# A change to a kernel

A Trainium2 kernel in raw Bass. Each change is traced through the code before it is run; then its result is given, and at the end why.

## The inputs

From the reference program:

~~~python
D_MODEL = 1024
BATCH = 1
SEQ = 1024
DEPTH = 1
GRID_W = 64
CTX_LEN = 256
HEAD_DIM = 64
A_HEADS = 8
A_KV_HEADS = 2
A_WINDOW = 128
A_BLOCK = 128
B_HEADS = 8
NA_MAX_KH = 8
NA_KW = 16
NA_ROW_BLOCK = 2
A_WIDTH = A_HEADS * HEAD_DIM
A_KV_WIDTH = A_KV_HEADS * HEAD_DIM
B_WIDTH = B_HEADS * HEAD_DIM
MIX_WIDTH = A_WIDTH + B_WIDTH
IN_COLS = A_WIDTH + 2 * A_KV_WIDTH + 3 * B_WIDTH
FFN_HIDDEN = -(-8 * D_MODEL // (3 * 256)) * 256
N_MOD = 6
ROPE_BASE = 10000.0
EPS = 1e-6
CHUNK = 64
N_MIXERS = 4
GLA_HEADS = 4
GLA_DK = (D_MODEL // 2) // GLA_HEADS
GLA_DV = D_MODEL // GLA_HEADS
GLA_GATE_RANK = 16
GLA_TAU = 16.0
GLA_IN = 2 * GLA_HEADS * GLA_DK + 2 * GLA_HEADS * GLA_DV + GLA_GATE_RANK
POOL_WINDOWS = (2, 4, 8, 16)
POOL_GROUPS = len(POOL_WINDOWS)
POOL_GW = D_MODEL // POOL_GROUPS
SSD_DINNER = 2 * D_MODEL
SSD_HEADDIM = 64
SSD_HEADS = SSD_DINNER // SSD_HEADDIM
SSD_GROUPS = 4
SSD_HPG = SSD_HEADS // SSD_GROUPS
SSD_STATE = 128
SSD_CONV = 4
SB_HEADS = 16
def setup_inputs(seed=0):
    out = dict(first_inputs(seed))
    for name, value in second_inputs(seed + 1).items():
        if name != "x":
            out[name + "_2"] = value
    return out
def setup_inputs(seed=0):
    import zlib
    import numpy as np
    out = dict(_drawn_inputs(seed))
    spreads = {}
    factors = {'norm1_g': 3.813,
     'qn_a': 8.0,
     'kn_a': 8.0,
     'sink_a': 8.0,
     'qn_b': 8.0,
     'kn_b': 8.0,
     'rpb_b': 8.0,
     'on_a': 3.027,
     'on_b': 3.03,
     'ffn_norm_w_2': 4.519,
     'final_norm_w_2': 2.851,
     'gla_norm_w_2': 5.305,
     'ffn_conv_b_2': 4.504}
    for name, (base, spread) in spreads.items():
        noise = np.random.default_rng([zlib.crc32(name.encode()), seed]).standard_normal(out[name].shape)
        drawn = base * np.exp(spread * noise) if base else spread * noise
        out[name] = __import__('jax').numpy.asarray(drawn.astype(out[name].dtype))
    for name, factor in factors.items():
        out[name] = (out[name] * factor).astype(out[name].dtype)
    return out
~~~

## The kernel

This version passes the check below. Parts that the changes do not touch are left out, as marked.

~~~python
from contextlib import ExitStack
import numpy as np
import concourse.bass as bass
from concourse import mybir
F = mybir.dt.float32
R = mybir.dt.float32r
BF = mybir.dt.bfloat16
ALU = mybir.AluOpType
ACT = mybir.ActivationFunctionType
AX = mybir.AxisListType.X
KB = 1024
BIG = 1.0e30
C_ID, C_ONE, C_BLK, C_PERM, C_SUF, C_DV, C_ML, C_MR = [128 * i for i in range(8)]
C_IND = 1024
C_EPS = 1026
C_N = 1032
# ... lines 17 to 30 left out
DNG = [4, 2, 4, 4, 4, 4]
# ... lines 32 to 51 left out
        self.sem, self.at, self.n = sem, {}, 0
    def mark(self, event):
        self.n += 1
        assert self.at.setdefault(event, self.n) == self.n, event
        return self.sem, 1
# ... lines 57 to 90 left out
def slab_of(kind, m=0):
    return PLAN.index((kind, m))
def slab_src(T, s):
    kind, m = PLAN[s]
    return T["w_" + kind][m], 1024
def load_src(T, f, r):
# ... lines 97 to 99 left out
    k0, k = sum(DNG[:g]), DNG[g]
    return T["w_d" + f[1]][m][:, 128 * k0:128 * (k0 + k)], 128 * k
UNITS = [("k", 0, True)] + [("k", m, False) for m in range(4)] + [("q", m, True) for m in range(4)]
UNITS += [("v", m, False) for m in range(5)] + [("q", m, False) for m in range(4)]
NU = len(UNITS)
# ... lines 105 to 113 left out
ITEMS = []
for _n, (_kind, _h, _p) in enumerate(HEADS):
    for _b in range(8):
        if _kind == "a":
            _b0, _b1 = max(_b - 1, 0), min(_b + 1, 7)
            ITEMS.append((_n, _kind, _h, _p, _b, 128 * _b0, 128 * (_b1 - _b0 + 1)))
        else:
            ITEMS.append((_n, _kind, _h, _p, _b, B_START[_b], B_SIZE[_b]))
NI = len(ITEMS)
def scan_steps(x):
    return [(x // 2, 8 * (x % 2) + c) for c in range(8)] if 0 <= x < 8 else []
LAST_HALF = [1 if 256 + _it[6] > 512 else 0 for _it in ITEMS]
# ... lines 126 to 132 left out
def build(nc, T, out):
    o = 16512
    def at(name, off, shape, dt):
        return nc.alloc_sbuf_tensor_at(name, shape, dt, offset=off)
    cst = at("cst", o, [128, C_N], F); o += C_N * 4
# ... lines 138 to 156 left out
    AH = o
# ... lines 158 to 167 left out
    part_at = {"b11": V + 60 * KB, "b21": V + 76 * KB, "t2": V + 92 * KB, "t3": AH, "t1": AH + 16 * KB,
               "b22": AH + 32 * KB, "t4": AH + 48 * KB}
# ... lines 170 to 175 left out
    cu4 = at("cu4", V + 36 * KB, [128, 2, 512], F)
    cu2 = at("cu2", V + 40 * KB, [128, 2, 512], F)
    ID = cst[:, C_ID:C_ID + 128]
    EPS = cst[:, C_EPS:C_EPS + 1]
    ONE = cst[:, C_ONE:C_ONE + 128]
    P_QB, P_KA, P_KB, P_V = U, U + 16 * KB, U + 21 * KB, U + 41 * KB
    P_QA, P_CS = U + 66 * KB, U + 82 * KB
    P_SQ, P_RS, P_RP = U + 90 * KB, U + 95 * KB, U + 100 * KB
    mpe = at("mpe", AH, [128, NPM, 1024], F)
    mtl = at("mtl", AH + 32 * KB, [128, 8, 1024], F)
    crow = at("crow", U + 31 * KB, [128, 2, 1024], F)
    mjk = at("mjk", U + 100 * KB, [128, 1024], F)
    hch = at("hch", U, [128, 8, 256], R)
    hcl = at("hcl", U + 8 * KB, [128, 8, 256], R)
    qb = at("qb", P_QB, [128, 4, 1024], F)
    ka = at("ka", P_KA, [128, 1280], F)
    kb = at("kb", P_KB, [128, 4, 1280], F)
    vv = at("vv", P_V, [128, 10, 640], F)
    qa = at("qa", P_QA, [128, 4, 1024], F)
    cs = at("cs", P_CS, [128, 2, 1024], F)
    sq = at("sq", P_SQ, [128, 1280], F)
    rs = at("rs", P_RS, [128, 1280], F)
    rp = at("rp", P_RP, [128, 1024], F)
    vt = at("vt", P_RS, [128, 1280], F)
    rsq = at("rsq", P_CS, [128, 1024], F)
    rsl = at("rsl", A_W + 4 * KB, [128, 1024], F)
    xw = at("xw", P_V, [128, 8, 1280], F)
    xq = at("xq", P_KA, [128, 3, 1280], F)
    pp = at("pp", AH, [128, 3, 896], F)
    pt = at("pt", AH + 11 * KB, [128, 2, 2, 7, 128], R)
    qs = [at(f"qs{z}", a, [128, 1024], R) for z, a in enumerate([A_W, AH + 25 * KB])]
    qx = at("qx", A_W + 8 * KB, [128, 1024], R)
# ... lines 208 to 214 stand in the diff
    cb = at("cb", P_V, [128, 1024], F)
    mr = at("mr", P_V + 4 * KB, [128, 3, 1024], F)
    oa = at("oa", P_CS, [128, 8, 512], F)
    ob = at("ob", P_QA, [128, 8, 512], F)
    xt = at("xt", U, [128, 8, 1024], F)
    x2 = at("x2", U + 32 * KB, [128, 1024], F)
    sqt = at("sqt", U + 36 * KB, [128, 2, 1024], F)
    rs2 = at("rs2", U + 32 * KB, [128, 1024], F)
    tt_ = at("tt_", U + 48 * KB, [128, 3, 1024], F)
    fh = [at(f"fh{j}", V + 60 * KB + 4 * KB * j if j < 6 else AH + 4 * KB * (j - 6), [128, 1024], R) for j in range(8)]
    fl = [at(f"fl{j}", V + 84 * KB + 4 * KB * j if j < 6 else AH + 4 * KB * (j - 4), [128, 1024], R) for j in range(8)]
    ff = [at(f"ff{j}", V + 84 * KB + 4 * KB * j if j < 6 else AH + 4 * KB * (j - 4), [128, 1024], F) for j in range(8)]
    sg = at("sg", U + 16 * KB, [128, 2, 1024], F)
    pr = at("pr", U + 24 * KB, [128, 2, 1024], F)
    vo = at("vo", U, [128, 4, 8, 256], F)
    gq = at("gq", U + 32 * KB, [128, 4, 1024], F)
    gd = at("gd", U + 48 * KB, [128, 8, 512], F)
    gst = at("gst", U + 64 * KB, [128, 8, 256], F)
    gt2 = at("gt2", U + 72 * KB, [128, 2, 1024], F)
    gsq = at("gsq", U + 80 * KB, [128, 2, 1024], F)
    gz = at("gz", U + 88 * KB, [128, 512], F)
    ge = at("ge", U + 90 * KB, [128, 512], F)
    glr = at("glr", U + 92 * KB, [32, 1024], F)
    wg2 = at("wg2", U + 96 * KB, [32, 512], F)
    grs = at("grs", U + 104 * KB, [128, 1024], F)
    go_ = at("go_", U + 88 * KB, [128, 2, 2, 1024], F)
    ub = at("ub", U, [128, 4, 1026], F)
    tg = at("tg", U + 4 * 4104, [128, 2, 1024], F)
    tv = at("tv", U + 4 * 4104 + 8 * KB, [128, 2, 1024], F)
    rs3 = at("rs3", U + 92 * KB, [128, 1024], F)
    def flat(x):
        return x.rearrange("p a b -> p (a b)")
# ... lines 247 to 249 left out
    with ExitStack() as ctx:
        S = [ctx.enter_context(nc.psum_tensor(f"S{i}", [128, 1024], F)) for i in range(3)]
# ... lines 252 to 270 left out
        scored, weighed, joined, swung = signal("scored"), signal("weighed"), signal("joined"), signal("swung")
        gated, held_g, kv_made, o_made = signal("gated"), signal("held_g"), signal("kv_made"), signal("o_made")
        a_set, a_sq, a_ln, a_rs, a_aff = (signal("a_" + n) for n in ("set", "sq", "ln", "rs", "aff"))
        a_vv, a_k, a_exp, a_pt, a_out, a_bt = (signal("a_" + n) for n in ("vv", "k", "exp", "pt", "out", "bt"))
        a_sink, a_osq, a_hh, a_act = (signal("a_" + n) for n in ("sink", "osq", "hh", "act"))
        a_gate, a_gd, a_v, a_q, a_o, a_gsq = (signal("a_" + n) for n in ("gate", "gd", "v", "q", "o", "gsq"))
        a_ub, a_tap, a_y = signal("a_ub"), signal("a_tap"), signal("a_y")
        d_mod, d_mv, d_xr, d_hh, d_hl, d_ev = (signal("d_" + n) for n in ("mod", "mv", "xr", "hh", "hl", "ev"))
        d_nrm, d_rp, d_set, d_ot, d_nm, d_pl = (signal("d_" + n) for n in ("nrm", "rp", "set", "ot", "nm", "pl"))
# ... lines 280 to 285 left out
        p_out, p_osc, p_x2, p_fl, p_gsq = (signal("p_" + n) for n in ("out", "osc", "x2", "fl", "gsq"))
# ... lines 287 to 331 left out
        def unit_rs(u):
            return rsl if u == NU - 1 else rsq if u > VALUES else rs
# ... lines 334 to 338 left out
        def tensor_program(e):
# ... lines 340 to 447 left out
            def unit_sums(u, j=None):
                kind, m, rope = UNITS[u]
                if u == NU - 2:
                    SL.i = 0
                if kind == "v":
# ... lines 453 to 456 left out
                    for i in range(8):
                        e.transpose(S[j][:, 128 * i:128 * i + 128], src[:, 128 * i:128 * i + 128], ID)
                    e.transpose(M[jc][:, 0:128], src[:, 1024:1152], ID)
                    e.transpose(M[jc][:, 128:256], src[:, 1152:1280], ID).then_inc(*turned.mark(u))
# ... lines 461 to 465 left out
                blk = cst[:, C_BLK:C_BLK + 128]
# ... lines 467 to 472 left out
            def unit_rope(u):
# ... lines 474 to 476 left out
                dst = ka[:, :] if kind == "k" else qa[:, m, :]
                j = SL.take(e, ("rope", u), (d_rp, u))
                pm = cst[:, C_PERM:C_PERM + 128]
                e.wait_ge(*d_nrm(u))
                e.matmul(S[j][:, 0:512], pm, dst[:, 0:512], start=True, stop=True)
                e.matmul(S[j][:, 512:1024], pm, dst[:, 512:1024], start=True, stop=True).then_inc(*roped.mark(u))
# ... lines 483 to 486 left out
            for s in range(2, NU):
                fill = [None] * 8
                if s >= 3:
                    fill[0] = lambda: unit_rope(s - 3)
                    if UNITS[s - 3][2]:
                        SL.i += 1
                fill[3] = lambda: unit_sums(s - 1)
                if s == 2:
                    unit_sums(0)
                if s == NU - 1:
                    SL.i = 1
                cx = UNITS[s][0] != "q"
                gemm(s, s, None, None, [(d_ev, s)], [(d_ev, ("c", s))], (hch, hcl) if cx else None, fill)
            SL.i = 2
            last_sum = SL.take(e, ("sum", NU - 1), (a_ln, NU - 1))
            bank = [S[2][:, 0:512], S[2][:, 512:1024]]
            given_s = [list(SL.back[0]), list(SL.back[1])]
            given_b = [list(SL.back[2]), list(SL.back[2])]
            given_m = [list(ML.back[0]), list(ML.back[1])]
            nb = [0]
            def take_bank(*back):
                k = nb[0] % 2
                nb[0] += 1
                for signal_, event in given_b[k]:
                    e.wait_ge(*signal_(event))
                given_b[k] = list(back)
                return k
            def keep_warm(n):
                k = take_bank()
                e.wait_ge(*a_set("masks"))
                for _ in range(n):
                    e.matmul(bank[k], idb[:, :], mlb[:, :].unsqueeze(1).to_broadcast([128, 4, 128]), start=True, stop=True)
# ... lines 519 to 527 stand in the diff
                if i < 2:
                    for signal_, event in given_s[s]:
                        e.wait_ge(*signal_(event))
                else:
                    e.wait_ge(*a_exp(i - 2))
                if i >= 6:
                    e.wait_ge(*a_out(i - 6))
                if i >= 4:
                    join(i - 4)
                if b == 0:
                    e.wait_ge(s_head[z], 16 * HEAD_LOADS[n])
                    if n < 1:
                        e.wait_ge(*d_k(n))
                    else:
                        e.wait_ge(*p_k(n))
                D, Q = S[s], qs[z][:, 128 * b:128 * b + 128]
                w, n1 = 256 + L, min(256, L)
                parts = [(0, 256, 1024, None)]
                if kind == "a":
                    parts.append((256, 256 + n1, k0, (256, mlb) if b > 0 else (384, mrb)))
                    if L > 256:
                        parts.append((512, w, k0 + 256, (512, mrb)))
                else:
                    parts += [(256, 512, k0, None), (512, w, k0 + 256, None)]
                for c0, c1, kc, m in parts:
                    e.matmul(D[:, c0:c1], Q, kh[z][:, kc:kc + c1 - c0], start=True, stop=False)
                    i_ = e.matmul(D[:, c0:c1], Q, kl[z][:, kc:kc + c1 - c0], start=False, stop=m is None)
                    if m is not None:
                        i_ = e.matmul(D[:, m[0]:m[0] + 128], idb[:, :], m[1][:, :], start=False, stop=True)
                i_.then_inc(*scored.mark(i))
            def turn_weights(i):
                n, kind, h, p, b, k0, L = ITEMS[i]
                nt = (256 + L + 127) // 128
                e.wait_ge(*a_exp(i))
                for half in range(2):
# ... lines 563 to 566 left out
                    for x in tiles:
                        i_ = e.transpose(bank[k][:, 128 * (x - 4 * half):128 * (x - 4 * half) + 128],
                                         pp[:, i % 3, 128 * x:128 * x + 128], ID)
                    i_.then_inc(*turned.mark((i, half)))
            def weigh(i):
                n, kind, h, p, b, k0, L = ITEMS[i]
                nt = (256 + L + 127) // 128
# ... lines 574 to 581 left out
                for x, v in enumerate([8, 9] + [k0 // 128 + x for x in range(nt - 2)]):
                    i_ = e.matmul(M[i % 2][:, 0:256], vh[:, n % 2, v, :], pt[:, i % 2, :, x, :], start=x == 0, stop=x == nt - 1)
                i_.then_inc(*weighed.mark(i))
            for i in range(NI + 4):
                if i < NI:
                    scores(i)
                    if i == 1:
                        unit_sums(NU - 1, last_sum)
                        e.wait_ge(*d_set("pad"))
                else:
                    if i < NI + 2:
                        e.wait_ge(*a_exp(i - 2))
                    e.wait_ge(*a_out(i - 6))
# ... lines 595 to 603 left out
            SL.back = [[(a_out, NI - 2)], [(a_out, NI - 1)], given_b[0] + given_b[1]]
            ML.back = [[(d_ot, NI - 2)], [(d_ot, NI - 1)]]
            def turn_out(k):
                n, f = k // 4, k % 4
                buf = (oa, ob)[n]
                if k == 0:
                    SL.take(e, "turn", (a_hh, ("out", 0, 1)), (d_hl, ("out", 0, 1)))
                for half in range(2):
                    if k:
                        ML.take(e, ("turn", k, half), (a_hh, ("out", k, half)), (d_hl, ("out", k, half)))
                    dst = turned_out(k, half)
                    for b in range(4):
                        e.wait_ge(*(p_osc if n == 0 or b == 1 else d_osc)((n, 4 * half + b)))
                        i = e.transpose(dst[:, 128 * b:128 * b + 128], buf[:, 4 * half + b, 128 * f:128 * f + 128], ID)
# ... lines 618 to 736 left out
            def turn_kv(w):
# ... lines 738 to 741 left out
                for i in range(8):
                    i_ = e.transpose(S[j][:, 128 * i:128 * i + 128], gt2[:, n % 2, 128 * i:128 * i + 128], ID)
# ... lines 744 to 757 left out
            def decay_d(i):
# ... lines 759 to 761 left out
                e.matmul(Dm, cst[:, C_SUF:C_SUF + 128], gz[:, :], start=True, stop=True).then_inc(*held_g.mark(("d", i)))
                for h in range(4):
                    i_ = e.matmul(M[jg][:, 16 * h + 2 * i:16 * h + 2 * i + 2], gz[:, 128 * h:128 * h + 128],
                                  cst[:, C_IND:C_IND + 2], start=True, stop=True)
# ... lines 766 to 808 left out
            def head_sums(h):
                j = SL.take(e, ("hs", h), (a_ln, ("hs", h)))
                e.wait_ge(*p_gsq(h))
                e.matmul(S[j][:, 0:512], cst[:, C_DV:C_DV + 128], gsq[:, 0, 0:512], start=True, stop=True)
                e.matmul(S[j][:, 512:1024], cst[:, C_DV:C_DV + 128], gsq[:, 0, 512:1024], start=True, stop=True).then_inc(*summed.mark(("hs", h)))
# ... lines 814 to 841 left out
        def scalar_program(e):
            def split_hi(w):
# ... lines 844 to 853 left out
                e.activation(flat(wh[:, w % 2, :, :])[:, 0:n], raw[:, w % 3, 0:n], ACT.Copy).then_inc(*w_hi.mark(w))
            e.wait_ge(*l_const(0))
            e.activation(csl[:, :], csl[:, :], ACT.Silu).then_inc(*a_set.mark("csl"))
            e.activation(idb[:, :], ID, ACT.Copy)
            e.activation(mlb[:, :], cst[:, C_ML:C_ML + 128], ACT.Copy)
            e.activation(mrb[:, :], cst[:, C_MR:C_MR + 128], ACT.Copy).then_inc(*a_set.mark("masks"))
# ... lines 860 to 875 left out
            for k in range(8):
# ... lines 877 to 882 left out
                e.activation(hh[:, k, :], xk[:, 0:1024], ACT.Copy).then_inc(*a_hh.mark(("in", k)))
                e.wait_ge(*a_aff(("c", k)))
                e.activation(hch[:, k, :], xk[:, 1024:1280], ACT.Copy).then_inc(*a_hh.mark(("inc", k)))
            def unit_norm(u):
                kind, m, rope = UNITS[u]
                j = SL.of["sum", u]
                if kind == "v":
# ... lines 890 to 893 left out
                    e.activation(vv[:, 0:8, c:c + 128], S[j][:, :].rearrange("p (a b) -> p a b", b=128), ACT.Copy)
                    e.activation(vv[:, 8:10, c:c + 128], M[jc][:, 0:256].rearrange("p (a b) -> p a b", b=128), ACT.Copy).then_inc(*a_vv.mark(u))
                    return
                dst, w = unit_tile(u)
# ... lines 898 to 903 left out
                e.activation(sq[:, 0:w], dst[:, 0:w], ACT.Square).then_inc(*a_sq.mark(u))
                if u == NU - 1:
                    return
                e.wait_ge(*summed(u))
                if u > 0:
                    e.wait_ge(*d_nrm(max(v for v in range(u) if UNITS[v][0] != "v")))
# ... lines 910 to 914 left out
                last = u
                if kind == "k":
                    last = ("c", u)
                    e.activation(rs[:, 1024:1280], M[ML.of["sum", u]][:, 0:256], ACT.Ln, bias=EPS).then_inc(*a_ln.mark(last))
                e.wait_ge(*a_ln(last))
                e.activation(rs[:, 0:w], rs[:, 0:w], ACT.Exp, scale=-0.5).then_inc(*a_rs.mark(u))
            split_hi(2)
            unit_norm(0)
            split_hi(3)
            e.wait_ge(*l_cb(0))
            e.activation(cb[:, :], cb[:, :], ACT.Silu).then_inc(*a_set.mark("cb"))
            for s in range(2, NU):
                if s == NU - 1:
                    e.wait_ge(*made(NU - 2))
                    e.wait_ge(*p_rope(ROPED))
                    e.activation(qs[0][0:64, :], qa[0:64, 0, :], ACT.Copy).then_inc(*a_k.mark(("q", 0)))
                    e.activation(kh[0][0:64, :], ka[0:64, :], ACT.Copy).then_inc(*a_k.mark(("k", 0)))
                unit_norm(s - 1)
                if s + 2 < NU:
                    split_hi(s + 2)
                if s == VALUES:
                    e.wait_ge(*a_vv(VALUES - 1))
                    e.wait_ge(*p_rope(ROPED))
                    for n in range(2):
                        e.activation(vh[:, n, :, 0:64], vv[:, :, 64 * n:64 * n + 64], ACT.Copy).then_inc(*a_k.mark(("v", n)))
            e.wait_ge(*l_sink(0))
            e.activation(snk[:, 8:16], snk[:, 0:8], ACT.Copy, scale=-1.0).then_inc(*a_set.mark("sink"))
            unit_norm(NU - 1)
            def out_square(n, b, got):
                c = 8 * n + b
                if got is not None:
                    e.wait_ge(*p_out(got))
# ... lines 947 to 953 stand in the diff
                e.wait_ge(*a_osq(("sq", 8 * n + 7)))
                e.activation(ors[:, o8], oss[:, o8], ACT.Ln, bias=EPS, scale=1.0 / 512).then_inc(*a_osq.mark(("ln", n)))
            def out_exp(n):
                o8 = slice(8 * n, 8 * n + 8)
                e.wait_ge(*a_osq(("ln", n)))
                e.activation(ors[:, o8], ors[:, o8], ACT.Exp, scale=-0.5).then_inc(*a_osq.mark(("r", n)))
            for i in range(NI + 4):
                if i < NI:
                    n, kind, h, p, b, k0, L = ITEMS[i]
                    if kind == "b" and b == 0:
                        e.wait_ge(*l_bias(h))
                        e.activation(bt[h % 2][:, :], bt[h % 2][:, :], ACT.Copy, scale=-1.0).then_inc(*a_bt.mark(h))
                if i >= 4:
                    n, kind, h, p, b, k0, L = ITEMS[i - 4]
                    if kind == "a" and b % 4 == 3:
                        c = 8 * (n % 4) + b - 3
                        e.wait_ge(*a_exp(i - 4))
                        e.activation(dsn[:, c:c + 4], nmx[:, c:c + 4], ACT.Exp, bias=snk[:, h:h + 1]).then_inc(*a_sink.mark((n, b // 4)))
                if 1 <= i <= NI:
                    k0, L = ITEMS[i - 1][5:]
                    nt = (256 + L + 127) // 128
                    for half in range(1 + LAST_HALF[i - 1]):
                        x = min(4, nt - 4 * half)
                        k = BANK[i - 1, half]
                        src = S[2][:, 512 * k:512 * k + 128 * x]
                        e.wait_ge(*turned((i - 1, half)))
                        if i >= 3:
                            e.wait_ge(*weighed(i - 3))
                        e.activation(flat(pt[:, (i - 1) % 2, 0, 4 * half:4 * half + x, :]), src, ACT.Copy).then_inc(*a_pt.mark((i - 1, half)))
                if i < NI:
                    n, kind, h, p, b, k0, L = ITEMS[i]
                    c, w = b + 8 * (n % 4), 256 + L
                    e.wait_ge(*d_nm(i))
                    if i >= 3:
                        e.wait_ge(*turned((i - 3, LAST_HALF[i - 3])))
                    e.activation(pp[:, i % 3, 0:w], S[i % 2][:, 0:w], ACT.Exp, bias=nmx[:, c:c + 1], scale=-1.0,
                                 accum_out=den[:, c:c + 1]).then_inc(*a_exp.mark(i))
                    if i == 0:
# ... lines 992 to 1003 stand in the diff
                    out_ln(0)
                    e.wait_ge(*a_ln(NU - 1))
                    e.activation(rsl[:, :], rsl[:, :], ACT.Ln, bias=EPS).then_inc(*a_ln.mark("last"))
                    out_exp(0)
                    e.wait_ge(*a_ln("last"))
                    e.activation(rsl[:, :], rsl[:, :], ACT.Exp, scale=-0.5).then_inc(*a_rs.mark(NU - 1))
                if i == NI:
                    split_hi(FIRST["out"])
                    for b in range(4):
                        out_square(1, b, (15, 0) if b == 0 else None)
                if i == NI + 2:
                    split_hi(FIRST["out"] + 1)
                    e.preload_act_table_set("natural_log")
            w0 = FIRST["out"]
            def turn_out(k):
                g = vec[:, V_ONA + k:V_ONA + k + 1]
                for half in range(2):
                    e.wait_ge(*turned(("out", k, half)))
                    e.activation(hh[:, k, HALF[half]], turned_out(k, half), ACT.Copy, scale=g).then_inc(*a_hh.mark(("out", k, half)))
            def square(tag, k, res):
                one = tag == "out"
                a = 0 if one else k % 2
                if k == 6:
                    e.preload_act_table_set("natural_log")
                if k > 1 or (one and k > 0):
                    e.wait_ge(*p_x2((tag, k - (1 if one else 2))))
                if k == 7:
                    for c, r in enumerate(HALF):
                        e.wait_ge(*d_res((res, c)))
                        e.activation(sqt[:, a, r], xt[:, k, r], ACT.Square).then_inc(*a_sq.mark((tag, 7, c)))
                    return
                e.wait_ge(*d_res(res))
                e.activation(sqt[:, a, :], xt[:, k, :], ACT.Square).then_inc(*a_sq.mark((tag, k)))
            def rstd(tag, dst):
                j = SL.of[tag]
                for c, r in enumerate(HALF):
                    e.wait_ge(*summed((tag, c)))
                    e.activation(dst[:, r], S[j][:, r], ACT.Ln, bias=EPS).then_inc(*a_ln.mark((tag, c)))
                for c, r in enumerate(HALF):
                    e.wait_ge(*a_ln((tag, c)))
                    e.activation(dst[:, r], dst[:, r], ACT.Exp, scale=-0.5).then_inc(*a_rs.mark((tag, c)))
            def normed(tag):
                rstd(tag, rs2)
                for c, r in enumerate(HALF):
                    e.wait_ge(*d_y((tag, 0, c)))
                    e.activation(hh[:, 0, r], tt_[:, TT[tag, 0], r], ACT.Copy).then_inc(*a_hh.mark((tag, 0) if c else (tag, 0, 0)))
                for k in range(1, 8):
                    e.wait_ge(*d_y((tag, k)))
                    e.activation(hh[:, k, :], tt_[:, TT[tag, k], :], ACT.Copy).then_inc(*a_hh.mark((tag, k)))
# ... lines 1053 to 1063 left out
            def block_hi(f, w0, n):
# ... lines 1065 to 1072 left out
                e.activation(flat(wbh[wslot(f, n)][:, :, :])[:, 0:x.shape[1]], x, ACT.Copy).then_inc(*w_hi.mark((f, n)))
# ... lines 1074 to 1083 left out
            def part_hi(f, part, j):
# ... lines 1085 to 1089 left out
                e.activation(th[part][:, j, :], src, ACT.Copy).then_inc(*a_th.mark((f, part, j)))
            def keep(f, t):
# ... lines 1092 to 1096 left out
                e.activation(cp1[:, q % 2, :], quarter(q, p), ACT.Copy).then_inc(*a_cp.mark((f, q)))
# ... lines 1098 to 1136 left out
            def ffn(f, w0, tag, shift, out_tag):
# ... lines 1138 to 1161 left out
                if f == "f2":
                    e.wait_ge(*d_set("ub"))
                for s in range(3):
                    n = FIRST_BLOCKS.index((s, 1))
                    e.wait_ge(*made((f, n)))
                    if f == "f2":
                        e.activation(ub[:, s, 2:1026], S[s][:, :], ACT.Copy).then_inc(*a_ub.mark((f, s)))
# ... lines 1169 to 1175 left out
                if f == "f2":
# ... lines 1177 to 1179 left out
                    for h in range(2):
                        e.activation(ub[:, 3, 2 + 512 * h:514 + 512 * h], M[h][:, :], ACT.Copy).then_inc(*a_ub.mark((f, 3, h)))
# ... lines 1182 to 1191 left out
                for g, m in DOWN:
                    t = down_at(g, m)
                    block_hi(f, w0, t + RING)
                    if g == len(DNG) - 1:
                        square(out_tag, m, (f, t))
                        if out_tag == "out" and m < 7:
                            e.wait_ge(*a_sq((out_tag, m)))
                            e.activation(xt[:, m, :], xt[:, m, :], ACT.Copy, scale=vec[:, V_FIN + m:V_FIN + m + 1]).then_inc(*a_y.mark((out_tag, m)))
# ... lines 1200 to 1204 left out
            def turn_kv(w):
                kind, m = PLAN[w]
                if kind == "gv":
# ... lines 1208 to 1210 left out
                    e.activation(vo[:, m // 2, :, 128 * (m % 2):128 * (m % 2) + 128],
                                 S[SL.of["turn", w]][:, :].rearrange("p (a b) -> p a b", b=128), ACT.Copy).then_inc(*a_v.mark(m))
# ... lines 1213 to 1253 left out
            def read_out():
                h, c = lag.pop(0)
                if c % 8 == 7:
# ... lines 1257 to 1260 left out
                    e.activation(go_[:, h % 2, :, x:x + 512], S[SL.of["o", h, c // 8]][:, :].rearrange("p (a b) -> p a b", b=512),
                                 ACT.Copy).then_inc(*a_o.mark((h, c // 8)))
# ... lines 1263 to 1274 left out
            for m in range(4):
# ... lines 1276 to 1279 left out
                e.activation(gq[:, m, :], S[SL.of[w]][:, :], ACT.Copy, scale=float(128 ** -0.5)).then_inc(*a_q.mark(m))
            def form(k):
# ... lines 1282 to 1284 left out
                e.activation(hh[:, k, :], vo_part(k), ACT.Copy).then_inc(*a_hh.mark(("go", k)))
# ... lines 1286 to 1304 left out
        def vector_program(e):
# ... lines 1306 to 1309 left out
            for n in range(16 - NPM):
# ... lines 1311 to 1313 left out
                for i in range(2):
# ... lines 1315 to 1318 left out
                    e.tensor_tensor_reduce(mjk[:, :], mtl[:, n, :], crow[:, i, :], 1.0, 0.0, ALU.mult, ALU.add,
# ... lines 1320 to 1322 left out
            e.tensor_tensor(mv[:, M_MOD + NPM:M_MOD + 16], mv[:, M_RAW + NPM:M_RAW + 16], vec[:, V_BMOD + NPM:V_BMOD + 16], ALU.add)
            e.tensor_tensor(mv[:, M_CMOD + NPM:M_CMOD + 16], mv[:, M_CMOD + NPM:M_CMOD + 16], vec[:, V_BMOD + NPM:V_BMOD + 16], ALU.add)
            e.wait_ge(*mod_made(NPM - 1))
            e.tensor_tensor(mv[:, M_MOD:M_MOD + NPM], mp[:, 0, :], vec[:, V_BMOD:V_BMOD + NPM], ALU.add)
            e.tensor_tensor(mv[:, M_CMOD:M_CMOD + NPM], mp[:, 1, :], vec[:, V_BMOD:V_BMOD + NPM], ALU.add).then_inc(*d_mv.mark("cmod"))
            e.wait_ge(*d_mv("cmod"))
            e.scalar_tensor_tensor(mv[:, M_G1:M_G1 + 8], mv[:, M_MOD + 8:M_MOD + 16], 1.0, vec[:, V_N1:V_N1 + 8],
                                   ALU.add, ALU.mult).then_inc(*d_mv.mark("g1"))
            e.wait_ge(*d_mv("g1"))
            e.scalar_tensor_tensor(mv[:, M_GC:M_GC + 8], mv[:, M_CMOD + 8:M_CMOD + 16], 1.0, vec[:, V_N1:V_N1 + 8],
                                   ALU.add, ALU.mult).then_inc(*d_mv.mark("gc"))
# ... lines 1334 to 1349 left out
            def unit_take(u):
                kind, m, rope = UNITS[u]
                e.wait_ge(*made(u))
                if kind == "v":
# ... lines 1354 to 1356 left out
                    elif m == 1:
                        e.wait_ge(*d_nrm(u - 2))
# ... lines 1359 to 1365 left out
            def unit_norm(u):
# ... lines 1367 to 1369 left out
                dst, w = unit_tile(u)
# ... lines 1371 to 1376 left out
                e.scalar_tensor_tensor(dst[:, 0:w], dst[:, 0:w], g, unit_rs(u)[:, 0:w], ALU.mult, ALU.mult).then_inc(*d_nrm.mark(u))
# ... lines 1378 to 1386 left out
            def mod_rows(s):
                for n in range(4 * s - 4, 4 * s):
# ... lines 1389 to 1394 left out
                    e.tensor_tensor_reduce(r, r, cb[:, :], 1.0, 0.0, ALU.mult, ALU.add, mv[:, c:c + 1]).then_inc(*d_mr.mark(n))
# ... lines 1396 to 1399 left out
            for s in range(2, NU):
                if s >= 3:
                    unit_rope(s - 3)
                if s < NU - 1:
                    unit_norm(s - 1)
                if s == NU - 1:
# ... lines 1406 to 1408 left out
                    e.wait_ge(*w_lo(NU - 1))
# ... lines 1410 to 1414 left out
            def mod_rest():
                e.wait_ge(*d_mr(31))
                e.tensor_tensor(mv[:, M_MOD + 16:M_MOD + 48], mv[:, M_RAW + 16:M_RAW + 48], vec[:, V_BMOD + 16:V_BMOD + 48],
                                ALU.add).then_inc(*d_mv.mark("mod"))
                e.wait_ge(*d_mv("mod"))
                e.scalar_tensor_tensor(mv[:, M_G2:M_G2 + 8], mv[:, M_MOD + 32:M_MOD + 40], 1.0, vec[:, V_N2:V_N2 + 8],
                                       ALU.add, ALU.mult).then_inc(*d_mv.mark("g2"))
            def take_out(i):
                n, kind, h, p, b, k0, L = ITEMS[i]
                if b % 4 == 3:
                    c, half = 8 * (n % 4) + b - 3, b // 4
                    if kind == "a":
                        e.wait_ge(*a_sink((n, half)))
                        e.tensor_tensor(den[:, c:c + 4], den[:, c:c + 4], dsn[:, c:c + 4], ALU.add).then_inc(*d_rdn.mark(("d", n, half)))
                        e.wait_ge(*d_rdn(("d", n, half)))
                    else:
                        e.wait_ge(*a_exp(i))
                    if n >= 4:
                        e.wait_ge(*p_out((n - 4, half)))
                    e.reciprocal(rdn[:, c:c + 4], den[:, c:c + 4]).then_inc(*d_rdn.mark((n, half)))
            for i in range(NI + 4):
                if i >= 4:
                    take_out(i - 4)
                if i < NI:
                    n, kind, h, p, b, k0, L = ITEMS[i]
                    c, w, D = b + 8 * (n % 4), 256 + L, S[i % 2]
                    nm = nmx[:, c:c + 1]
                    e.wait_ge(*scored(i))
                    if n >= 4:
                        e.wait_ge(*d_rdn((n - 4, b // 4)))
                    if kind == "a":
                        e.tensor_reduce(nm, D[:, 0:w], AX, ALU.min).then_inc(*d_nm.mark(("r", i)))
                        e.wait_ge(*d_nm(("r", i)))
                        if i == 0:
                            e.wait_ge(*a_set("sink"))
                        e.tensor_scalar(nm, nm, snk[:, 8 + h:9 + h], None, ALU.min).then_inc(*d_nm.mark(i))
                    else:
                        e.tensor_reduce(nm, D[:, 0:256], AX, ALU.min).then_inc(*d_nm.mark(("r", i)))
                        e.wait_ge(*d_nm(("r", i)))
                        if b == 0:
                            e.wait_ge(*a_bt(h))
                        e.tensor_tensor_reduce(D[:, 256:w], D[:, 256:w], bt[h % 2][:, B_COL[b]:B_COL[b] + L], 1.0, nm,
# ... lines 1457 to 1464 stand in the diff
                        unit_norm(NU - 1)
                if 1 <= i <= NI:
                    k0, L = ITEMS[i - 1][5:]
                    nt = (256 + L + 127) // 128
                    for half in range(1 + LAST_HALF[i - 1]):
                        x = min(4, nt - 4 * half)
                        k = BANK[i - 1, half]
                        src = S[2][:, 512 * k:512 * k + 128 * x]
                        hi, lo = (flat(pt[:, (i - 1) % 2, y, 4 * half:4 * half + x, :]) for y in (0, 1))
                        e.wait_ge(*a_pt((i - 1, half)))
                        e.tensor_tensor(lo, src, hi.bitcast(F), ALU.subtract).then_inc(*d_pl.mark((i - 1, half)))
                if 2 <= i < NI + 2:
                    e.wait_ge(*weighed(i - 2))
                    if i >= 4:
                        e.wait_ge(*joined(i - 4))
# ... lines 1480 to 1485 stand in the diff
                                           ALU.mult, ALU.subtract).then_inc(*d_hl.mark(("out", k, half)))
            def weight_sums(f, q, parts):
                a, b = rf[2 * q % 4], rf[(2 * q + 1) % 4]
                a11, a12, a21, a22 = a[:, 0:512], a[:, 512:1024], b[:, 0:512], b[:, 512:1024]
                for p in parts:
                    if p == 5:
                        e.wait_ge(*l_rf(load_index(f, 2 * q)))
                        e.wait_ge(*l_rf(load_index(f, 2 * q + 1)))
                        if q >= 4:
                            e.wait_ge(*w_lo((f, AT[q - 2, 5])))
                        i = e.tensor_tensor(s1t[:, q % 2, :], a21, a22, ALU.add)
                    elif p == 7:
                        e.wait_ge(*d_s((f, q, 5)))
                        i = e.tensor_tensor(a21, a11, a21, ALU.subtract)
                    elif p == 6:
                        e.wait_ge(*d_s((f, q, 7)))
                        e.wait_ge(*w_lo((f, AT[q, 1])))
                        i = e.tensor_tensor(a11, s1t[:, q % 2, :], a11, ALU.subtract)
                    else:
                        e.wait_ge(*d_s((f, q, 6)))
                        e.wait_ge(*w_lo((f, AT[q, 2])))
                        i = e.tensor_tensor(a12, a12, a11, ALU.subtract)
                    i.then_inc(*d_s.mark((f, q, p)))
            def residual(m, w, res, gate, halves):
                j = SL.of[w]
                for c, r in enumerate(HALF if halves else (slice(0, 1024),)):
                    e.wait_ge(*made(("half", w) if halves and c == 0 else w))
                    x = xt[:, m, r]
                    if gate is not None:
                        i = e.scalar_tensor_tensor(x, S[j][:, r], gate, x, ALU.mult, ALU.add)
                    else:
                        i = e.tensor_tensor(x, S[j][:, r], x, ALU.add)
# ... lines 1518 to 1541 left out
            for b in (0, 2, 3, 4, 6, 7):
                e.tensor_scalar(ob[:, b, :], ob[:, b, :], ors[:, 8 + b:9 + b], None, ALU.mult).then_inc(*d_osc.mark((1, b)))
# ... lines 1544 to 1550 left out
            def part_sums(f, tag, gain, shifted):
# ... lines 1552 to 1570 left out
                for j in range(4):
# ... lines 1572 to 1575 left out
                    e.tensor_tensor(tf["t2"][:, j, :], tf["t3"][:, j, :], a0, ALU.add).then_inc(*d_t.mark((f, "t2", j)))
# ... lines 1577 to 1583 left out
            def quarter_sum(f, t):
# ... lines 1585 to 1589 left out
                if p == 2:
                    e.wait_ge(*a_cp((f, q)))
                    e.tensor_tensor(quarter_dst(f, q, 11), cp1[:, s, :], quarter(q, 2), ALU.add).then_inc(*d_c.mark((f, q, 11)))
                elif p == 6:
                    if q >= 4:
                        e.wait_ge(*d_c((f, q - 2, 21)))
                    e.tensor_tensor(cu2[:, s, :], cp1[:, s, :], quarter(q, 6), ALU.add).then_inc(*d_u.mark((f, q, 6)))
                    e.wait_ge(*d_u((f, q, 6)))
                    e.tensor_tensor(cu4[:, s, :], cu2[:, s, :], quarter(q, 5), ALU.add).then_inc(*d_u.mark((f, q, 5)))
                elif p == 7:
                    e.wait_ge(*d_u((f, q, 5)))
                    e.tensor_tensor(quarter_dst(f, q, 22), cu4[:, s, :], quarter(q, 7), ALU.add).then_inc(*d_c.mark((f, q, 22)))
                    e.tensor_tensor(cu2[:, s, :], cu2[:, s, :], quarter(q, 7), ALU.add).then_inc(*d_u.mark((f, q, 7)))
                elif p == 3:
                    e.tensor_tensor(quarter_dst(f, q, 12), cu4[:, s, :], quarter(q, 3), ALU.add).then_inc(*d_c.mark((f, q, 12)))
                else:
                    e.wait_ge(*d_u((f, q, 7)))
                    e.tensor_tensor(quarter_dst(f, q, 21), cu2[:, s, :], quarter(q, 4), ALU.add).then_inc(*d_c.mark((f, q, 21)))
# ... lines 1608 to 1628 left out
            def taps(q, s):
                n, buf = 2 * (q // 2) + s + (22 if q % 2 else 0), tv if q % 2 else tg
                e.wait_ge(*a_tap(("f2", q, s)))
                for i in range(2):
# ... lines 1633 to 1635 left out
                    e.scalar_tensor_tensor(buf[:, s, :], ub[:, 2 * (q % 2) + s, 1 - i:1025 - i], vec[:, c:c + 1], buf[:, s, :],
                                           ALU.mult, ALU.add).then_inc(*d_tap.mark(("f2", q, s, i)))
# ... lines 1638 to 1652 left out
            def ffn(f, dn, tag, gain, gate):
# ... lines 1654 to 1656 left out
                if f == "f2":
                    for s in range(4):
                        i = e.memset(ub[:, s, 0:2], 0.0)
                    i.then_inc(*d_set.mark("ub"))
# ... lines 1661 to 1708 left out
            e.memset(glr[:, :], 1.0).then_inc(*d_set.mark("glr"))
            e.wait_ge(*made(wl_))
            e.wait_ge(*d_set("glr"))
# ... lines 1712 to 1734 left out
            def state(h, c):
# ... lines 1736 to 1741 left out
                else:
# ... lines 1743 to 1745 left out
                    i = e.scalar_tensor_tensor(gst[:, n % 8, :], gst[:, (n - 1) % 8, :], ege[:, h, c:c + 1], M[n % 2][:, 0:256],
                                               ALU.mult, ALU.add)
# ... lines 1748 to 1785 left out
        def gpsimd_program(e):
# ... lines 1787 to 1795 left out
            def unit_rope(u):
# ... lines 1797 to 1806 left out
                e.tensor_tensor(x, x, rp[:, :], ALU.add).then_inc(*p_rope.mark(u))
            split_lo(2)
            split_lo(3)
            for s in range(2, NU):
                if s >= 3:
                    unit_rope(s - 3)
                if s + 2 < NU:
# ... lines 1814 to 1819 left out
            def head_in(n):
# ... lines 1821 to 1823 left out
                if n == 1:
                    e.wait_ge(*made(NU - 1))
                    e.wait_ge(*p_rope(ROPED))
                else:
                    e.wait_ge(*scored(8 * (n - 2) + 7))
                    i = 8 * (n - 1) - 1
                    e.wait_ge(*p_out((ITEMS[i - 4][0], ITEMS[i - 4][4] // 4)))
                    if 79 <= i < 111:
                        e.wait_ge(*p_osc((0, (i - 79) // 4)))
                if kind == "b" and n in (8, 14):
                    e.wait_ge(*d_nrm(NU - 2 if n == 8 else NU - 1))
                with_k = kind == "b" or n == 1
                e.tensor_copy(qs[z][own, :], src[own, :]).then_inc(*p_k.mark(("qh", n)))
                e.wait_ge(*p_k(("qh", n)))
                e.tensor_tensor(qx[own, :], src[own, :], qs[z][own, :].bitcast(F), ALU.subtract).then_inc(*p_k.mark(("ql", n) if with_k else n))
                if with_k:
                    k = kb[:, p - 4, :] if kind == "b" else ka[:, :]
                    e.tensor_copy(kh[z][own, :], k[own, :]).then_inc(*p_k.mark(("kh", n)))
                    e.wait_ge(*p_k(("kh", n)))
                    e.tensor_tensor(kl[z][own, :], k[own, :], kh[z][own, :].bitcast(F), ALU.subtract).then_inc(*p_k.mark(n))
                e.wait_ge(*p_k(n))
            def value_in(n):
                z, c = n % 2, 128 + 64 * (n - 8)
                v, h_, l_ = vv[:, :, c:c + 64], vh[:, z, :, 0:64], vh[:, z, :, 64:128]
                e.wait_ge(*weighed(8 * (n - 2) + 7))
                if n == 8:
                    e.wait_ge(*a_vv(VALUES))
                e.tensor_copy(h_, v).then_inc(*p_v.mark(("h", n)))
                e.wait_ge(*p_v(("h", n)))
                e.tensor_tensor(l_, v, h_.bitcast(F), ALU.subtract).then_inc(*p_v.mark(n))
            head_in(1)
            for i in range(NI + 4):
                if i >= 4:
                    n, kind, h, p, b, k0, L = ITEMS[i - 4]
# ... lines 1858 to 1865 stand in the diff
                    n, b = ITEMS[i][0], ITEMS[i][4]
                    if b == 1 and 1 <= n < 15:
                        head_in(n + 1)
                    if b == 2 and 7 <= n < 15:
                        value_in(n + 1)
                if i % 4 == 3 and 79 <= i < 111:
                    b = (i - 79) // 4
                    if b == 0:
                        e.wait_ge(*a_osq(("r", 0)))
                    e.tensor_scalar(oa[:, b, :], oa[:, b, :], ors[:, b:b + 1], None, ALU.mult).then_inc(*p_osc.mark((0, b)))
                if i == NI:
                    split_lo(FIRST["out"])
            w0 = FIRST["out"]
            split_lo(w0 + 1)
            e.wait_ge(*a_osq(("r", 1)))
            for b in (1, 5):
                e.tensor_scalar(ob[:, b, :], ob[:, b, :], ors[:, 8 + b:9 + b], None, ALU.mult).then_inc(*p_osc.mark((1, b)))
            def square(tag, k):
                a = 0 if tag == "out" else k % 2
                if k == 7:
                    return
                e.wait_ge(*a_sq((tag, k)))
                if k == 0:
                    e.tensor_copy(x2[:, :], sqt[:, a, :]).then_inc(*p_x2.mark((tag, k)))
                else:
                    e.wait_ge(*p_x2((tag, k - 1)))
                    e.tensor_tensor(x2[:, :], x2[:, :], sqt[:, a, :], ALU.add).then_inc(*p_x2.mark((tag, k)))
            def normed(tag):
                for k in (1, 3, 5, 7):
                    e.wait_ge(*a_hh((tag, k)))
                    e.tensor_tensor(hl[:, k, :], tt_[:, TT[tag, k], :], hh[:, k, :].bitcast(F), ALU.subtract).then_inc(*p_hl.mark((tag, k)))
            def block_lo(f, n):
# ... lines 1898 to 1960 left out
            def read_out():
                h, c = lag.pop(0)
                if c == 15:
                    e.wait_ge(*a_gsq(h))
                    e.tensor_tensor(gsq[:, 0, :], gsq[:, 0, :], gsq[:, 1, :], ALU.add).then_inc(*p_gsq.mark(h))
# ... lines 1966 to 1989 left out
        def sync_program(e):
# ... lines 1991 to 2000 left out
            e.dma_start(cst[:, :], T["cst"]).then_inc(*l_const.inc(0))
# ... lines 2002 to 2050 left out
            e.wait_ge(*made(NU - 1))
# ... lines 2052 to 2054 left out
            for i in range(NI):
                n, kind, h, p, b, k0, L = ITEMS[i]
# ... lines 2057 to 2070 left out
            e.wait_ge(*p_out((15, 1)))
            e.wait_ge(*joined(NI - 1))
# ... lines 2073 to 2213 left out
def constants():
# ... lines 2215 to 2217 left out
    c[:, C_ID:C_ID + 128] = np.eye(128, dtype=f)
# ... lines 2219 to 2260 left out
def layout(i):
    f = np.float32
    A = {}
    cst, cs = constants()
    A["cst"], A["cs"] = cst, cs
# ... lines 2266 to 2328 left out
~~~

## The check

Each version is built for the chip and then run in the instruction-level simulator with its race detector on. The run must end, and the outputs must be finite and agree with the reference within bounds. A version can fail by a data race, a semaphore race, a deadlock, NaN or inf, wrong values, a read of memory that it has not written, or a refusal by the build. The simulator fills memory that was never written with NaN and refuses most reads of bytes that still belong to an earlier tile.

## Change 1, to the kernel above

~~~diff
--- before.py
+++ after.py
@@ -208,7 +208,7 @@
     kh = [at(f"kh{z}", a, [128, 1280], R) for z, a in enumerate([A_RAW, AH + 29 * KB])]
     kl = [at(f"kl{z}", a, [128, 1280], R) for z, a in enumerate([A_RAW + 5 * KB, AH + 41 * KB])]
     osq = at("osq", AH + 62 * KB, [128, 512], F)
-    ii = at("ii", AH + 39 * KB, [128, 64], F)
+    oh = at("oh", AH + 34 * KB, [128, 12, 128], F)
     ot = at("ot", AH + 61 * KB, [128, 2, 128], F)
     vh = at("vh", U + 98 * KB, [128, 2, 10, 128], R)
     bt = [at(f"bt{z}", a, [128, 1472], F) for z, a in enumerate([AH + 46 * KB, AH + 52 * KB])]
@@ -519,9 +519,7 @@
             def join(i):
                 s = i % 2
                 e.wait_ge(*d_ot(i))
-                if i == 0:
-                    e.wait_ge(*d_set("ii"))
-                e.matmul(S[s][:, 960:1024], ot[:, i % 2, :], ii[:, :], start=True, stop=True).then_inc(*joined.mark(i))
+                e.transpose(S[s][:, 896:1024], ot[:, i % 2, :], ID).then_inc(*joined.mark(i))
             def scores(i):
                 n, kind, h, p, b, k0, L = ITEMS[i]
                 s, z = i % 2, n % 2
@@ -947,7 +945,7 @@
                 if c > 0:
                     e.wait_ge(*a_osq(("sq", c - 1)))
                 else:
-                    e.wait_ge(*d_set("ii"))
+                    e.wait_ge(*d_set("pad"))
                 e.activation(osq[:, :], (oa, ob)[n][:, b, :], ACT.Square, accum_out=oss[:, c:c + 1]).then_inc(*a_osq.mark(("sq", c)))
             def out_ln(n):
                 o8 = slice(8 * n, 8 * n + 8)
@@ -992,12 +990,10 @@
                         e.wait_ge(*summed(NU - 1))
                         e.activation(rsl[:, :], S[SL.of["sum", NU - 1]][:, :], ACT.Copy).then_inc(*a_ln.mark(NU - 1))
                 if i >= 4:
-                    n, kind, h, p, b, k0, L = ITEMS[i - 4]
                     e.wait_ge(*joined(i - 4))
-                    if i == 4:
-                        e.wait_ge(*d_nrm(NU - 2))
-                    e.activation((oa if kind == "a" else ob)[:, b, 64 * h:64 * h + 64], S[i % 2][:, 960:1024],
-                                 ACT.Copy).then_inc(*a_out.mark(i - 4))
+                    if i >= 16:
+                        e.wait_ge(*p_out(("s", ITEMS[i - 16][0], ITEMS[i - 16][4] // 4)))
+                    e.activation(oh[:, (i - 4) % 12, :], S[i % 2][:, 896:1024], ACT.Copy).then_inc(*a_out.mark(i - 4))
                 if 68 <= i < 76:
                     out_square(0, i - 68, (7, 1) if i == 68 else None)
                 if i == 76:
@@ -1457,8 +1453,6 @@
                                                ALU.add, ALU.min, nm).then_inc(*d_nm.mark(i))
                     if i == 0:
                         e.memset(pp[:, :, 832:896], 0.0).then_inc(*d_set.mark("pad"))
-                    if i == 1:
-                        e.tensor_tensor(ii[:, :], cst[:, C_ID:C_ID + 64], cst[:, C_ID + 64:C_ID + 128], ALU.add).then_inc(*d_set.mark("ii"))
                     if i == 8:
                         mod_rest()
                     if i == 80:
@@ -1480,6 +1474,8 @@
                     e.tensor_reduce(ot[:, i % 2, :], M[i % 2][:, 0:256].rearrange("p (a b) -> p b a", b=128), AX, ALU.add).then_inc(*d_ot.mark(i - 2))
             def turn_out(k):
                 g = vec[:, V_ONA + k:V_ONA + k + 1]
+                if k < 2:
+                    e.wait_ge(*p_out(("s", 15, k)))
                 for half, r in enumerate(HALF):
                     e.wait_ge(*a_hh(("out", k, half)))
                     e.scalar_tensor_tensor(hl[:, k, r], turned_out(k, half), g, hh[:, k, r].bitcast(F),
@@ -1858,8 +1854,13 @@
                     if b % 4 == 3:
                         c = 8 * (n % 4) + b - 3
                         dst = (oa if kind == "a" else ob)[:, b - 3:b + 1, 64 * h:64 * h + 64]
+                        r = (i - 7) % 12
+                        if i == 7:
+                            e.wait_ge(*d_nrm(NU - 2))
+                        e.wait_ge(*a_out(i - 4))
+                        e.tensor_tensor(dst, oh[:, r:r + 4, 0:64], oh[:, r:r + 4, 64:128], ALU.add).then_inc(*p_out.mark(("s", n, b // 4)))
+                        e.wait_ge(*p_out(("s", n, b // 4)))
                         e.wait_ge(*d_rdn((n, b // 4)))
-                        e.wait_ge(*a_out(i - 4))
                         e.tensor_tensor(dst, dst, rdn[:, c:c + 4].unsqueeze(2).to_broadcast([128, 4, 64]),
                                         ALU.mult).then_inc(*p_out.mark((n, b // 4)))
                 if i < NI:
~~~

### Trace

1. Hunks in order.
 - `ii` (AH+39 KB, 256 B) goes; `oh` [128,12,128] F arrives at AH+34 KB.
 - PE `join`: the matmul into S[s][:, 960:1024] becomes `e.transpose` into S[s][:, 896:1024]; the `d_set("ii")` wait goes.
 - ACT `out_square`, c = 0: waits `d_set("pad")`.
 - ACT evacuation: writes `oh` slot (i-4)%12 and not oa/ob; gains `p_out(("s", ...))` from i = 16 and loses `d_nrm(NU - 2)`.
 - DVE: the `ii` build goes.
 - DVE `turn_out`: waits `p_out(("s", 15, k))` for k < 2.
 - Pool: an add of the two halves of `oh` into dst, with its own mark and wait, before the multiply; it takes the `d_nrm` wait.

2. Space. `oh` takes 12·128·4 = 6144 B, so AH+34 to AH+40 KB. Printed neighbours: pp ends at AH+10.5, pt covers 11 to 25, qs1 25 to 29, kh1 29 to 34, kl1 41 to 46, bt from 46, ot 61 to 62, osq 62 to 64. kh1 ends exactly at 34 KB and kl1 starts after 40 KB. The earlier mtl (AH+32 to 64 KB) overlaps; its DVE reads come before DVE's first `d_nm`, and ACT waits `d_nm(i)` for i = 0..4 before its first `oh` write. The placement of hh and hl is left out. The new waits fit hl at AH+32 KB with 4 KB per k. PE's projection reads of it precede join(0) on PE's in-order matmul stream, and ACT waits `joined(0)`.

3. Is the arithmetic the same? `ot[:, z, :]` holds 128 partitions, 64 from the high value columns and 64 from the low ones, by 128 queries. The old product with stacked identities gave [query, 64] = high + low. The transpose gives [query, 128], and Pool adds 0:64 to 64:128. All operands are F, ID is 128×128, and the output is fp32 in PSUM: legal, and the same sum.

4. Does the wider PSUM range hit scores? The pad memset covers pp columns 832:896 and pp is 896 wide, so w is at most 896; kind a reaches only 256+384 = 640. Columns 896:1024 stay clear. The range lies in the second bank of S[s], as 960:1024 did. The transpose may clear that bank's written bits, but join(i-4) is issued before the matmuls of scores(i), each group opening with `start=True`. The previous groups in that S ended with scores(i-2), guarded by `a_exp(i - 2)`. No open accumulation is cut.

5. Overwrite of the joined columns: join(2) at i = 6 writes S[0] after `a_out(0)`, ACT's read of the last contents. In the tail, i = 128 waits `a_out(122)`. The tail's join line is left out, but its wait is printed. ACT's read of that bank can run beside PE's scores of the same item. The Trainium skill's PSUM page warns by bank and quadrant, not by address, so this is a real question. The unmodified kernel reads 960:1024 of the very same bank between the same two signals; the change moves no bank there, so it adds no pair of banks that passed without it.

6. Slot ring, by hand. ACT i = 4 writes slot 0 (item 0), i = 7 slot 3, i = 15 slot 11. At i = 16 item 12 reuses slot 0, waiting on ("s", item 0's group), Pool's add at i = 7. At i = 19 item 15 takes slot 3, same group. Middle, i = 70: item 66, slot 6; it waits for item 54's group, n = 6, half 1, items 52..55, slots 4..7. Last, i = 131: item 127, slot 7, waits for item 115's group, items 112..115, slots 4..7. Pool's r = (i-7)%12 is 0, 4, 8, 0 for i = 7, 11, 15, 19, and at i = 131 is 4 for items 124..127. Slots match and r+4 never passes 12.

7. Does the added ACT wait close a cycle? ACT trip i needs Pool trip at most i-9. Pool trip x needs `a_out(x-4)` of ACT trip x, and `d_rdn`, which needs `a_sink` or `a_exp` by trip x. None needs ACT beyond Pool's own trip. ACT 68 waiting for p_out((7,1)) needs Pool trip 67, fed by ACT 67. The lag of 9 leaves no cycle.

8. Who now orders the first writes of oa? oa spans U+82 to 98 KB, over cs, rsq, sq and part of rs and vt. rsq is read by DVE's norm of unit NU-2; Pool waits `d_nrm(NU - 2)` at i = 7, its first write. sq for unit NU-1 is read by PE `unit_sums` at i = 1; Pool's `a_out(3)` follows `joined(3)`, later on PE. ACT's own writes there precede `a_out(3)`. ob lies over qa and is first written at Pool trip 67; qa's last head copy is head_in(7), on Pool, which ends with `e.wait_ge(*p_k(n))`. Ordered.

9. Pool's read after write. The multiply reads the add's result in place; `e.wait_ge(*p_out(("s", n, b // 4)))` stands between. Only SBUF operands are used, with shapes [128,4,64] on all three. `a_out(i-4)` comes before the add and covers four slots, since ACT is strict FIFO. The doubled p_out marks all come from Pool and are looked up by event, so the old keys follow the new counts.

10. Reuse after the loop. Under hl at AH+32 KB, hl[:,0] covers AH+32..36 KB, oh slots 0..3, last holding items 120..123, group (15,0). hl[:,1] covers 36..40 KB, slots 4..11, the last read being group (15,1). The waits for k = 0 and 1 name exactly these. Pool trips 127 and 131 need DVE's take_out(123) and take_out(127), both before turn_out on DVE. No cycle. Later AH users come after `turn_out`.

11. Removed `ii` waits. `d_set("pad")` is marked at DVE i = 0, after the mtl reads, and ACT's first square is at i = 68, long after d_nm(67). No printed line still names `ii`. ACT's dropped tuple unpacking leaves no later use of its names in the shown trip. Pool's `n, kind, h, p, b` are still set.

12. Weighing. The riskiest access is ACT's rewrite of an `oh` slot against Pool's add, closed by `e.wait_ge(*p_out(("s", ITEMS[i - 16][0], ITEMS[i - 16][4] // 4)))`. Next is hl over `oh`, closed by the `turn_out` wait, resting on an unseen address. No fault was found; the forecast is a pass.

Verdict before the run: it passes the check (chance of passing: 88 in 100).

### Result

The version passed the check. It also gave the right result on a Trainium2 chip.

## Why change 1 passed

A near version failed with a data race:

~~~text
RaceCondition: Single-core race (core 0)
WRITE(hl_68) without proper synchronization with prior op READ(oh_142) which is Pool instruction #171, but this WRITE is only synchronized with Pool instructions through #169.
Prior Instruction I-24722 :  PL TensorTensor wait:S[a_out]>=128 out=[dt.float32@ob_150_set+2496:[[4096, 128], [512, 4], [1, 64]]] in=[dt.float32@oh_142_set+512:[[1536, 128], [128, 4], [1, 64]], dt.float32@oh_142_set+576:[[1536, 128], [128, 4], [1, 64]]] op=AluOpType.add  update:S[p_out]++1
[cut]
~~~

From that version to this one:

~~~diff
--- before.py
+++ after.py
@@ -1475,4 +1475,6 @@
             def turn_out(k):
                 g = vec[:, V_ONA + k:V_ONA + k + 1]
+                if k < 2:
+                    e.wait_ge(*p_out(("s", 15, k)))
                 for half, r in enumerate(HALF):
                     e.wait_ge(*a_hh(("out", k, half)))
~~~

The place most easily broken is the hand-over of `oh` memory after the attention loop. `oh` occupies AH+34 KB to AH+40 KB. The near version's message shows that `hl`, written by `turn_out` on DVE, overlaps it.

The message names Pool's add into `ob` at +2496 elements, which is 4·512 + 7·64: head 7, blocks 4 to 7. Its inputs start at `oh`+512 elements, so they are slots 4 to 7, and it waits for `a_out` at 128. This is the add marked `("s", 15, 1)`, instruction #171. DVE was ordered with Pool only through #169.

Nothing else gave that order. For k below 4, PE transposes `oa`, waiting on `p_osc((0, b))`, and DVE then waits on `a_hh(("out", k, half))`. For k = 0 and 1 that chain never passes through the last `ob` group. The added `e.wait_ge(*p_out(("s", 15, k)))` for k below 2 supplies it, and the k = 1 wait names exactly #171. The message does not give the k of the write; k = 1 is likely.

The rule comes from the message: a write needs proper synchronization with another engine's earlier read of the same bytes. Inside the loop, reuse of slots is ordered by `p_out(("s", ITEMS[i - 16][0], ITEMS[i - 16][4] // 4))`. The chip run was also right.

The trace in hindsight. The forecast was right. Step 10 decided it: slots 0 to 3 end with group (15,0), the last read within slots 4 to 11 is group (15,1), and the two waits name these groups.

Step 5 is false in "ACT's read of that bank can run beside PE's scores of the same item": ACT first waits `d_nm(i)`, which follows `scored(i)`, and `scores(i+2)` waits `a_out(i-4)`, so they are ordered. Its closing by comparison with the old kernel was not needed.

Step 8 is false in "first written at Pool trip 67": trip 67 handles item 63, head 7, in `oa`; `ob` is first written at trip 71.

Steps 2 and 10 guessed the address of `hl`, whose line is left out; the message confirms the overlap.

To carry over. When a new staging buffer is laid over memory that a later phase writes, find its last reader on each engine and check that the first later writer waits for that read, since a dependency chain through other data may never pass it.
